# A change to a kernel

A Trainium2 kernel in Tile for eight cores. Each change is traced through the code before it is run; then its result is given, and at the end why.

## The inputs

From the reference program:

~~~python
D_MODEL = 2048
BATCH = 1
SEQ = 256
DEPTH = 2
GRID_W = 64
CTX_LEN = 256
N_MIXERS = 2
N_ATTN_LAYERS = (DEPTH + N_MIXERS - 1) // N_MIXERS
N_FOURIER_LAYERS = DEPTH // N_MIXERS
HEAD_DIM = 64
VALUE_DIM = 2 * HEAD_DIM
N_HEADS = D_MODEL // VALUE_DIM
Q_WIDTH = N_HEADS * 2 * HEAD_DIM
ATTN_WIDTH = N_HEADS * VALUE_DIM
ATTN_SCALE = HEAD_DIM ** -0.5
Q_BLOCK = 128
ROPE_THETA = 10000.0
ROPE_FREQS = HEAD_DIM // 4
FOURIER_GROUPS = 8
FOURIER_WIDTH = D_MODEL
FOURIER_GROUP_DIM = FOURIER_WIDTH // FOURIER_GROUPS
FFN_HIDDEN = ((8 * D_MODEL // 3 + 255) // 256) * 256
RMS_EPS = 1e-6
kernel_name = 'hybrid_diffattn_fnet_dit_trunk'
_drawn_inputs = setup_float32
def setup_float32(seed: int = 0) -> dict:
    key = jax.random.key(0)
    ks = jax.random.split(key, 16)
    nrm = jax.random.normal
    D = D_MODEL
    return {
        'x': nrm(ks[0], (BATCH, SEQ, D), jnp.float32),
        'c': nrm(ks[1], (BATCH, D), jnp.float32),
        'ctx': nrm(ks[2], (BATCH, CTX_LEN, D), jnp.float32),
        'c_ctx': nrm(ks[3], (D,), jnp.float32),
        'mod_w': nrm(ks[4], (DEPTH, D, 6 * D), jnp.float32) * (0.5 * D ** -0.5),
        'mod_b': 0.01 * nrm(ks[5], (DEPTH, 6 * D), jnp.float32),
        'norm_g': 1.0 + 0.05 * nrm(ks[6], (DEPTH, 4, D), jnp.float32),
        'ffn_w_gu': nrm(ks[7], (DEPTH, D, 2 * FFN_HIDDEN), jnp.float32) * D ** -0.5,
        'ffn_w_down': nrm(ks[8], (DEPTH, FFN_HIDDEN, D), jnp.float32) * FFN_HIDDEN ** -0.5,
        'attn_w_qkv': nrm(ks[9], (N_ATTN_LAYERS, D, 2 * Q_WIDTH + ATTN_WIDTH), jnp.float32) * D ** -0.5,
        'attn_w_o': nrm(ks[10], (N_ATTN_LAYERS, ATTN_WIDTH, D), jnp.float32) * ATTN_WIDTH ** -0.5,
        'attn_lambda': 0.1 * nrm(ks[11], (N_ATTN_LAYERS, 4, HEAD_DIM), jnp.float32),
        'attn_subln_g': 1.0 + 0.05 * nrm(ks[12], (N_ATTN_LAYERS, VALUE_DIM), jnp.float32),
        'four_w_in': nrm(ks[13], (N_FOURIER_LAYERS, D, FOURIER_WIDTH), jnp.float32) * D ** -0.5,
        'four_w_out': nrm(ks[14], (N_FOURIER_LAYERS, FOURIER_WIDTH, D), jnp.float32) * FOURIER_WIDTH ** -0.5,
    }
def setup_float32(seed=0):
    import zlib
    import numpy as np
    out = dict(_drawn_inputs(seed))
    spreads = {}
    factors = {}
    for name, (base, spread) in spreads.items():
        noise = np.random.default_rng([zlib.crc32(name.encode()), seed]).standard_normal(out[name].shape)
        drawn = base * np.exp(spread * noise) if base else spread * noise
        out[name] = __import__('jax').numpy.asarray(drawn.astype(out[name].dtype))
    for name, factor in factors.items():
        out[name] = (out[name] * factor).astype(out[name].dtype)
    return out
def setup_inputs():
    return {k: jnp.asarray(v).astype(jnp.bfloat16) for k, v in setup_float32(0).items()}
~~~

## The kernel

This version passes the check below. Parts that the changes do not touch are left out, as marked.

~~~python
import math
from contextlib import ExitStack
import numpy as np
import ml_dtypes
from concourse import mybir
import concourse.bass as bass
D = 2048
EPS = 1e-6
GROUPS = [list(range(8))]
def input_shard_spec():
    c = ("core_a", "core_b", "hbm")
    return {
# ... lines 13 to 19 left out
    bf = ml_dtypes.bfloat16
# ... lines 21 to 44 left out
def kernel(tc, ins, outs):
    nc = tc.nc
    bf = mybir.dt.bfloat16
# ... lines 48 to 50 left out
    AX = mybir.AxisListType
# ... lines 52 to 70 left out
    with ExitStack() as es:
        wp = es.enter_context(tc.sbuf_pool(name="w", bufs=7))
        cp = es.enter_context(tc.sbuf_pool(name="c", bufs=1))
        wk = es.enter_context(tc.sbuf_pool(name="wk", bufs=2))
        ap_ = es.enter_context(tc.sbuf_pool(name="act", bufs=1))
        pm = es.enter_context(tc.psum_pool(name="pm", bufs=8))
        es.enter_context(tc.manual_schedule())
        def wtile():
            return wp.tile([128, 16, 256], bf, name="w8", tag="w8")
        inflight = []
        def load(t, src, on=None, eng=None):
# ... lines 82 to 88 left out
        def dyn(src, c, s, lo, n):
            return src.rearrange("(k p) (s c) -> p k s c", p=128, c=c)[:, :, s, bass.ds(pid * (c // 8) + lo, n)]
        def load_k(w, src, on=None, parts=4):
            n = 16 // parts
            return [load(w[:, i * n : i * n + n], src[:, i * n : i * n + n], on if i == 0 else None) for i in range(parts)]
        def warm(n):
            ps = pm.tile([128, 384], f32, name="warm", tag="ps")
            for _ in range(n):
                nc.tensor.matmul(ps[:], lhsT=ident, rhs=cst[:], start=True, stop=True)
        def pe_tr(dst, src):
            nc.tensor.transpose(dst, src, ident)
# ... lines 100 to 112 stand in the diff
            nsent[0] += 1
            inc = cc.remote_dma_broadcast_einops(dst, src, remote_sem=sem, repeat="R p f -> S p R f")
            gate(cc.last_trigger, on)
            cc.wait_inc(sem, inc, acquire=[dst])
        xin = wk.tile([128, 1024], bf, name="xin", tag="k2", bufs=4)
        dummy = cp.tile([1, 2], f32, name="dummy")
        nc.vector.memset(dummy[:], 0.0)
        nc.scalar.activation(dummy[:, 0:1], dummy[:, 1:2], ACT.Square)
        for w, nm, eng, pd in ((0, "x", None, pid), (1, "ctx", nc.scalar, pida)):
            for hf in range(2):
                load(xin[64 * hf + 32 * w : 64 * hf + 32 * w + 32, :],
                     ins[nm][0, bass.ds(pd * 32, 32), 1024 * hf : 1024 * hf + 1024], eng=eng)
        modw = {}
        def load_mod(i, s, on=None, parts=4):
            modw[i, s] = wtile()
            return load_k(modw[i, s], dyn(ins["mod_w"][i], 2048, s, 0, 256), on, parts)
# ... lines 129 to 150 left out
        nc.vector.scalar_tensor_tensor(junk[:, 512:1024], xin[:, 512:1024], 1.0, xin[:, 512:1024], ALU.mult, ALU.mult,
                                       accum_out=ss[:, 1:2])
# ... lines 153 to 179 left out
        xpay = [wk.tile([128, 2, 8, 32], bf, name=f"xpay{w}", tag="k1", bufs=8) for w in range(2)]
# ... lines 181 to 183 left out
        def mod_thunks(i, s):
            ps = pm.tile([128, 2, 2], f32, name="mod_ps", tag="ps")
            w = modw[i, s]
            def mm(q, k):
                nc.tensor.matmul(ps[:, q, :], lhsT=w[:, k, 128 * q : 128 * q + 128], rhs=cT[:, k::16],
                                 start=(k == 0), stop=(k == 15))
            return ps, [lambda q=q, k=k: mm(q, k) for q in range(2) for k in range(16)]
        def mod_mm(i, s):
            ps, th = mod_thunks(i, s)
            for f in th:
                f()
            return ps
        def mod_scale(dst, i, s, gi, j=0, ps=None):
            ps = ps if ps is not None else mod_mm(i, s)
            t = cp.tile([128, 2], f32, name=f"ms{i}{s}{j}")
            nc.vector.scalar_tensor_tensor(t[:], ps[:, :, j], 1.0, b_own(i, s), ALU.add, ALU.add)
            nc.vector.scalar_tensor_tensor(dst, t[:], SQD, g_own(i, gi), ALU.mult, ALU.mult)
            return ps
        def mod_shift(dst, i, s, ps=None):
            ps = ps if ps is not None else mod_mm(i, s)
            return ps, nc.vector.tensor_tensor(dst, ps[:, :, 0], b_own(i, s), ALU.add)
        def mod_gate(i, s, gi, ps=None):
            a = cp.tile([128, 2], f32, name=f"gate{i}{s}")
            ps = ps if ps is not None else mod_mm(i, s)
            t = cp.tile([128, 2], f32, name=f"mg{i}{s}")
            nc.vector.tensor_tensor(t[:], ps[:, :, 0], b_own(i, s), ALU.add)
            nc.vector.scalar_tensor_tensor(a[:], t[:], SQD, g_own(i, gi), ALU.mult, ALU.mult)
            return a
        def weave(main, small, every=1, at=0):
            o, it = [], iter(small)
            for i, f in enumerate(main):
                o.append(f)
                if i >= at and (i - at) % every == 0:
                    g = next(it, None)
                    if g is not None:
                        o.append(g)
            return o + list(it)
        pay0 = cp.tile([128, 8], f32, name="pay0")
        p_sc = mod_scale(pay0[:, 0:2], 0, 1, 0)
        mod_scale(pay0[:, 4:6], 0, 1, 0, j=1, ps=p_sc)
        p_sh, _ = mod_shift(pay0[:, 2:4], 0, 0)
        last0 = nc.vector.tensor_tensor(pay0[:, 6:8], p_sh[:, :, 1], b_own(0, 0), ALU.add)
        wq, wk_, wv = wtile(), wtile(), wtile()
        qkv = ins["attn_w_qkv"][0]
        wqs = dyn(qkv, 2048, 0, 0, 256)
        load(wq[:, 0:4], wqs[:, 0:4], xready)
        load(wq[:, 4:8], wqs[:, 4:8], last0)
        load(wq[:, 8:12], wqs[:, 8:12])
        load(wq[:, 12:16], wqs[:, 12:16])
        rope = ap_.tile([128, 2, 256], f32, name="rope", tag="rv")
        load(rope[:], rope_d[:, :, :])
# ... lines 235 to 242 stand in the diff
        send(xacv, xpay[1][:].rearrange("p h j t -> p (h j t)"), on=dk[0])
        load_k(wv, dyn(qkv, 2048, 2, 0, 256))
        xown = ap_.tile([128, 2, 256], bf, name="xown")
        for t in range(2):
            load(xown[:, t, :], ins["x"][0, 128 * t : 128 * t + 128, bass.ds(pid * 256, 256)])
        lamt = cp.tile([128, 256], bf, name="lamt")
        load(lamt[:], ins["attn_lambda"].rearrange("a b c -> (a b c)").partition_broadcast(128))
        for s in (4, 3, 2):
# ... lines 251 to 259 stand in the diff
            tiles = []
            for m in range(0, 6, 2):
                w = wtile()
                for j in range(2):
                    mm = m + j
                    n = 128 if mm < 5 else 64
                    for r0_ in (0, 4):
                        load(w[0:n, 8 * j + r0_ : 8 * j + r0_ + 4, :],
# ... lines 268 to 276 stand in the diff
            d = dst[:, c, :].rearrange("p (r t) -> p r t", r=8)
            sc, sh = m0[:, R, col + q : col + q + 1], m0[:, R, col + 2 + q : col + 3 + q]
            if eng == 0:
                nc.vector.tensor_scalar(d, src, sc, sh, ALU.mult, ALU.add)
            else:
                nc.scalar.activation(d, src, ACT.Identity, scale=sc, bias=sh)
        for c in range(16):
            h_chunk(1 if c % 3 == 2 else 0, hTl, xal, c, 0)
        qp = pm.tile([128, 2, 256], f32, name="qp", tag="ps")
        kp = pm.tile([128, 2, 256], f32, name="kp", tag="ps")
# ... lines 287 to 294 left out
        def rope_apply(ps, raw, dst, sc):
# ... lines 296 to 298 left out
            t1 = wk.tile([128, 2, 256], f32, name="t1", tag="k2", bufs=4)
            t2 = wk.tile([128, 2, 256], f32, name="t2", tag="k2", bufs=4)
            nc.vector.scalar_tensor_tensor(t1[:], ps[:], sc, rope[:, 0:1, :].to_broadcast([128, 2, 256]), ALU.mult, ALU.mult)
            nc.vector.tensor_tensor(t2[:], rp[:], rope[:, 1:2, :].to_broadcast([128, 2, 256]), ALU.mult)
            nc.vector.tensor_tensor(dst, t1[:], t2[:], ALU.add)
        kT = ap_.tile([128, 2, 512], bf, name="kT")
        qT = ap_.tile([128, 2, 256], bf, name="qT", tag="qu")
        for k in range(16):
            head_mm(qp, wq, hTl, k)
        rawq = rope_raw(qp, ASCL)
        rmsb = wk.tile([128, 8], bf, name="rmsb")
        nc.vector.tensor_copy(rmsb[:], rmsall[:, :, 0])
        rbp = pm.tile([128, 8, 32], f32, name="rbp", tag="ps")
        for R in range(8):
            nc.tensor.matmul(rbp[:, R, :], lhsT=rmsb[:, R : R + 1].to_broadcast([128, 128]), rhs=ident[:, 0:32],
# ... lines 314 to 322 stand in the diff
                rope_apply(qp, rawq, qT[:], ASCL)
            head_mm(kp, wk_, hTl, k)
        for c in range(16):
            h_chunk(1 if c % 3 == 2 else 0, hTc, xacv, c, 4)
        rawk = rope_raw(kp, 1.0)
        lprod = cp.tile([128, 2, 64], f32, name="lprod")
        lam4 = lamt[:].rearrange("p (a b d) -> p a b d", a=2, b=2)
        nc.vector.tensor_tensor(lprod[:], lam4[:, :, 0, :], lam4[:, :, 1, :], ALU.mult)
        lsum = cp.tile([128, 2], f32, name="lsum")
        nc.vector.reduce_sum(lsum[:], lprod[:], AX.X)
        lexp = cp.tile([128, 2], f32, name="lexp")
# ... lines 334 to 346 left out
        oready = []
# ... lines 348 to 365 left out
                p = wk.tile([128, 512], bf, name=f"p{c}", tag="k1", bufs=8)
# ... lines 367 to 399 left out
        def at_n(T, op, orr):
            on = wk.tile([128, 2, 128], bf, name="on", tag="s5", bufs=12)
# ... lines 402 to 407 left out
        def flat(t):
            return t.rearrange("p a b -> p (a b)")
# ... lines 410 to 430 left out
        nc.scalar.activation(V[:, 2:4, :], vp1[:], ACT.Copy)
        tpo = pm.tile([128, 2, 2, 128], bf, name="tpo", tag="ps")
        for q in range(2):
            for t in range(2):
                pe_tr(tpo[:, q, t, :], xown[:, t, 128 * q : 128 * q + 128])
# ... lines 436 to 451 stand in the diff
        xx = wk.tile([128, 2, 256], bf, name="xx")
        nc.gpsimd.tensor_tensor(xx[:], xb[:], xb[:], ALU.mult)
        def run(mms, hooks=None):
            for i, f in enumerate(mms):
                if hooks and i in hooks:
                    hooks[i]()
                f()
            if hooks and len(mms) in hooks:
                hooks[len(mms)]()
        def proj(parts):
            yp = [pm.tile([128, 128], f32, name="yp", tag="ps") for _ in range(2)]
            n = len(parts)
            def mm(idx, q):
                w, mv = parts[idx]
                nc.tensor.matmul(yp[q][:], lhsT=w[:, 128 * q : 128 * q + 128], rhs=mv, start=(idx == 0), stop=(idx == n - 1))
            return yp, [lambda i=i, q=q: mm(i, q) for i in range(n) for q in range(2)]
        twos = cp.tile([128, 1], bf, name="twos")
# ... lines 469 to 477 stand in the diff
                self.xx1 = wk.tile([128, 2, 256], bf, name="xx")
                self.h = [dict(), dict()]
                self.r1b = wk.tile([128, 1, 256], bf, name="r1b")
                self.sy = wk.tile([128, 2], f32, name="sy")
                self.ry = wk.tile([128, 2], bf, name="ry")
                self.r1 = wk.tile([128, 2], bf, name="r1")
                nc.gpsimd.memset(self.hN[:, :, 129:130], 0.0)
            def small(self, nm):
                return wk.tile([128, 2, 128], bf, name=nm, tag="s5", bufs=12)
# ... lines 487 to 495 stand in the diff
                for j, (sq, v) in enumerate(parts):
                    for q in range(2):
                        nc.tensor.matmul(stp[:, j : j + 1], lhsT=sq[:, q, :], rhs=v, start=(q == 0), stop=(q == 1))
                stb = wk.tile([128, n], f32, name=nm)
                return stp, stb
# ... lines 501 to 513 stand in the diff
                stp, stb = self.sums("st2", [(self.xx[:, :, 128 * T : 128 * T + 128], ones[:, 0:1]),
                                             (d["zz"], ones[:, 0:1]), (d["xz"], twos[:])])
                nc.vector.tensor_copy(stb[:], stp[:])
                send(sta[:, self.idx, T, :, 1:4], stb[:])
            def b1a(self, T):
                d = self.h[T]
                nc.vector.reduce_sum(self.sy[:, T : T + 1], sta[:, self.idx, T, :, 0], AX.X)
                nc.gpsimd.tensor_tensor(self.ry[:, T : T + 1], self.sy[:, T : T + 1], mhalf[:, 0:1], ALU.pow)
            def b1b(self, T):
                d = self.h[T]
                d["ryb"] = wk.tile([128, 1, 128], bf, name="ryb")
                bp = pm.tile([128, 128], f32, name="bp", tag="ps")
                nc.tensor.matmul(bp[:], lhsT=self.ry[:, T : T + 1].to_broadcast([128, 128]), rhs=ident, start=True, stop=True)
                nc.vector.tensor_copy(d["ryb"][:, 0, :], bp[:])
            def b2a(self, a=0, b=2):
                h = slice(a, b)
                S = wk.tile([128, 2, 3], f32, name="S")[:, h]
                nc.vector.reduce_sum(S, sta[:, self.idx, h, :, 1:4].rearrange("p t r s -> p t s r"), AX.X)
                qy = wk.tile([128, 2], f32, name="qy")[:, h]
                nc.vector.reciprocal(qy, self.sy[:, h])
                e = wk.tile([128, 2], f32, name="e")[:, h]
                nc.vector.tensor_tensor(e, self.ry[:, h], S[:, :, 2], ALU.mult)
                nc.vector.tensor_tensor(qy, S[:, :, 1], qy, ALU.mult)
                nc.vector.scalar_tensor_tensor(e, S[:, :, 0], D * EPS, e, ALU.add, ALU.add)
                nc.vector.tensor_tensor(e, e, qy, ALU.add)
                nc.gpsimd.tensor_tensor(self.r1[:, h], e, mhalf[:, h], ALU.pow)
            def b2b(self, a=0, b=2):
                bp = pm.tile([128, 256], f32, name="bp", tag="ps")
                for T in range(a, b):
# ... lines 543 to 548 stand in the diff
                zv = zbuf[:, T].rearrange("p r (q t) -> p (r q) t", q=2)
                t = {}
                CG = [slice(0, 2), slice(2, 4), slice(4, 8), slice(8, 12), slice(12, 16)]
                def mul(g):
                    n = CG[g].stop - CG[g].start
                    t[g] = wk.tile([128, n, 128], bf, name="tt", tag="k1", bufs=8)
# ... lines 555 to 570 stand in the diff
            def late(self, T):
# ... lines 572 to 583 stand in the diff
                return v.rearrange("p (a t) -> p a t", a=2)[:, :, 0:128]
# ... lines 585 to 598 stand in the diff
                nc.vector.scalar_tensor_tensor(a[0:n, :], g[0:n, :], bias[0:n, 0:1], sg[0:n, :], ALU.add, ALU.mult)
# ... lines 600 to 608 stand in the diff
            run([lambda m=m, k=k, s=s: mm(b3[m], m, k, s, 0, 129, k == 0, False)
                 for k in range(16) for m in range(3) for s in range(2)], hooks0)
            n = 0
            for m in range(3):
                run([lambda k=k, s=s: mm(b3[m], m, k, s, 130, 258, False, k == 15)
                     for k in range(16) for s in range(2)], hooks1[m])
                if m > 0:
                    evac(m - 1, b3[m - 1])
                    early[m - 1]()
            evac(2, b3[2])
# ... lines 619 to 625 stand in the diff
            return [(dn[m // 2][0 : MW[m], 8 * (m % 2) + R, :], hall[m][0 : MW[m], R, 128 * T : 128 * T + 128])
                    for m in ms for R in range(8)]
# ... lines 628 to 634 stand in the diff
        y1, mms = proj(wo_parts(1))
        c0 = P1.c(0)
        run(mms, {10: lambda: (P1.s1(0), P1.s1b(0)), 28: lambda: (P1.s2(0), P1.shift_vec())})
        P1.a(1, y1)
        P1.b1a(0)
# ... lines 640 to 699 stand in the diff
        def fin_T(t0, t1, hooks={}):
            up = pm.tile([128, 2, t1 - t0], f32, name="up", tag="ps")
            for k in range(16):
                if k in hooks:
                    hooks[k]()
                for q in range(2):
                    nc.tensor.matmul(up[:, q, :], lhsT=fin[:, k, 128 * q : 128 * q + 128], rhs=P2.hN[:, k, t0:t1],
                                     start=(k == 0 and q == 0), stop=(k == 15 and q == 1), skip_group_check=True)
            return up
        def fin_u(T, up):
            ts = slice(128 * T, 128 * T + 128)
            ur = wk.tile([128, 2, 128], f32, name="ur", tag="k1", bufs=8)
            nc.vector.tensor_tensor(ur[:], up[:, :, 0:128], P2.r1b[:, :, ts].to_broadcast([128, 2, 128]), ALU.mult)
            for q in range(2):
                nc.vector.tensor_scalar(uT[:, q, ts], ur[:, q, :], fbias[:, q : q + 1], None, ALU.add)
        def fin_v(T):
            ts = slice(128 * T, 128 * T + 128)
            vps = [pm.tile([128, 256], f32, name="vps", tag="ps") for _ in range(2)]
            for j in range(2):
                for q in range(2):
                    nc.tensor.matmul(vps[j][:], lhsT=uT[:, q, ts], rhs=dft[:, q, 256 * j : 256 * j + 256],
                                     start=(q == 0), stop=(q == 1))
            nc.scalar.activation(vb[:, T, 0:256], vps[0][:], ACT.Copy)
# ... lines 723 to 744 stand in the diff
            n = 0
            for t in range(2):
                for part, mat in ((0, 0), (1, 2)):
                    for m in range(2):
                        nc.tensor.matmul(fp[:, m, :], lhsT=vb[:, t, 256 * part + 128 * m : 256 * part + 128 * m + 128],
                                         rhs=dft[:, t, 256 * mat + 128 * K : 256 * mat + 128 * K + 128],
                                         start=(n == 0), stop=(n == 7), skip_group_check=True)
                        n += 1
            if K == 0:
                nc.scalar.activation(fT[K][:], fp[:], ACT.Copy)
# ... lines 755 to 770 stand in the diff
        y1, mms = proj(fo_parts(1))
        c0 = P3.c(0)
        run(mms, {10: lambda: (P3.s1(0), P3.s1b(0)), 28: lambda: (P3.s2(0), P3.shift_vec())})
        P3.a(1, y1)
        P3.b1a(0)
# ... lines 776 to 807 stand in the diff
            for j in range(2):
# ... lines 809 to 850 stand in the diff
~~~

## The check

Each version is built for the chip and then run in the instruction-level simulator with its race detector on. The run must end, and the outputs must be finite and agree with the reference within bounds. A version can fail by a data race, a semaphore race, a deadlock, NaN or inf, wrong values, a read of memory that it has not written, or a refusal by the build. The simulator fills memory that was never written with NaN and refuses most reads of bytes that still belong to an earlier tile. Tile gives a tile its slot at its first write; tiles of one tag take their slots in the order in which the code first writes them, while other ready work may be reordered; a deadlock over slots is found when the kernel is built. The race detector takes semaphore waits and drains, with what follows from them, as order. Queue order serves between TensorE's matmuls and transposes, except in the row-tile case below; on another engine it does not order a compute instruction's write after an earlier compute instruction's read, whatever the distance. It also counts as data races, when nothing orders them, two engines on one PSUM bank and 32-partition quadrant, reads included; two matmuls from different row tiles of one tiling mode into one bank and quadrant; and two Pool instructions in which different Q7 cores both read or both write the same 16 partitions, the cores being counted from each operand's start partition. A wait on an engine's compute instruction covers its earlier compute instructions. Most reads of SBUF or PSUM bytes last written under another tensor's name are refused, padding included.

## Change 1, to the kernel above

~~~diff
--- before.py
+++ after.py
@@ -100,13 +100,14 @@
         HB = [ap_.tile([128, 2, 8, 256], bf, name=f"hb{j}") for j in range(3)]
         hall = [HB[m // 2][:, m % 2] for m in range(6)]
         zbuf = ap_.tile([128, 2, 8, 256], bf, name="zbuf")
+        xbuf = ap_.tile([128, 8, 512], bf, name="xbuf")
         sta = cp.tile([128, 4, 2, 8, 4], f32, name="sta")
         mm_ = cp.tile([128, 4, 8, 8], f32, name="mm_")
         m0, m1, m2, m3 = [mm_[:, j] for j in range(4)]
         rmsall = cp.tile([128, 8, 1], f32, name="rmsall")
         cc = es.enter_context(tc.collective(
             replica_groups=GROUPS,
-            shared_outs=[b[:] for b in HB] + [zbuf[:], sta[:], mm_[:], rmsall[:]], sems=50))
+            shared_outs=[b[:] for b in HB] + [zbuf[:], xbuf[:], sta[:], mm_[:], rmsall[:]], sems=56))
         nsent = [0]
         def send(dst, src, on=None):
             sem = cc.sems[nsent[0]]
@@ -235,8 +236,9 @@
         dk = load_k(wk_, dyn(qkv, 2048, 1, 0, 256))
         xal = HB[1][:].rearrange("p a r f -> p (a r f)").rearrange("p (r f) -> p r f", r=8)
         xacv = HB[2][:].rearrange("p a r f -> p (a r f)").rearrange("p (r f) -> p r f", r=8)
-        hTc = wtile()
-        nc.gpsimd.memset(hTc[:, 0, 0:1], 0.0)
+        hTc, hTl = wtile(), wtile()
+        for w in (hTc, hTl):
+            nc.gpsimd.memset(w[:, 0, 0:1], 0.0)
         send(xal, xpay[0][:].rearrange("p h j t -> p (h j t)"))
         send(m0, pay0[:])
         send(rmsall[:], rms0[:])
@@ -251,9 +253,15 @@
             load_mod(0, s)
         wo = wtile()
         load_k(wo, ins["attn_w_o"][0].rearrange("(k p) n -> p k n", p=128))
-        def load_gu(i, lo, n, s, on=None):
-            w = ap_.tile([128, 16, n], bf, name=f"gu{lo}", tag=f"gu{lo}", bufs=2)
-            load_k(w, dyn(ins["ffn_w_gu"][i], 5632, s, lo, n), on, parts=8 if lo == 0 else 4)
+        def load_gu(i, s, on=None):
+            w = ap_.tile([128, 16, 384], bf, name="gu0", tag="gu0", bufs=2)
+            load_k(w, dyn(ins["ffn_w_gu"][i], 5632, s, 0, 384), on, parts=8)
+            return w
+        def load_gu_hi(i, on=None):
+            w = ap_.tile([128, 16, 640], bf, name="gu384", tag="gu384")
+            load_k(w[:, :, 0:320], dyn(ins["ffn_w_gu"][i], 5632, 0, 384, 320), on)
+            load_k(w[:, :, 384:640], dyn(ins["ffn_w_gu"][i], 5632, 1, 384, 256))
+            load_k(w[:, :, 320:384], dyn(ins["ffn_w_gu"][i], 5632, 1, 640, 64), parts=1)
             return w
         def load_dn(i):
             src = ins["ffn_w_down"][i].rearrange("(R h) n -> R h n", R=8)
@@ -268,9 +276,8 @@
                              src[r0_ : r0_ + 4, 128 * mm : 128 * mm + n, :].rearrange("R p n -> p R n"))
                 tiles.append(w)
             return tiles
-        gu0 = [[load_gu(0, 0, 384, s) for s in range(2)], []]
-        gu1 = [[], []]
-        hTl = ap_.tile([128, 16, 256], bf, name="hTl", tag="xT", bufs=2)
+        gu0 = [[load_gu(0, s) for s in range(2)], None]
+        gu1 = [[], None]
         def h_chunk(eng, dst, srcv, c, col):
             R, q = c // 2, c % 2
             src = srcv[:, :, 32 * c : 32 * c + 32]
@@ -314,9 +321,9 @@
                              start=True, stop=True)
         rmst = wk.tile([128, 8, 32], bf, name="rmst")
         nc.vector.tensor_copy(rmst[:], rbp[:])
-        xT = ap_.tile([128, 16, 256], bf, name="xT0", tag="xT", bufs=2)
+        gx = ap_.tile([128, 16, 256], bf, name="gx")
         for c in range(16):
-            nc.gpsimd.tensor_tensor(xT[:, c, :].rearrange("p (r t) -> p r t", r=8), xal[:, :, 32 * c : 32 * c + 32],
+            nc.gpsimd.tensor_tensor(gx[:, c, :].rearrange("p (r t) -> p r t", r=8), xal[:, :, 32 * c : 32 * c + 32],
                                     rmst[:], ALU.mult)
         for k in range(16):
             if k == 4:
@@ -436,16 +443,16 @@
         at_a(U[2])
         o0 = at_o(U[0:2])
         at_a(U[3])
+        p4 = mod_mm(0, 4)
+        pay1 = cp.tile([128, 4], f32, name="pay1")
+        mod_scale(pay1[:, 0:2], 0, 4, 2, ps=p4)
+        send(m1[:, :, 0:2], pay1[:, 0:2])
         at_n(0, *o0)
         o1 = at_o(U[2:4])
-        p4 = mod_mm(0, 4)
         p3 = mod_mm(0, 3)
         at_n(1, *o1)
-        load_mod(0, 5, oready[1])
-        pay1 = cp.tile([128, 4], f32, name="pay1")
-        mod_scale(pay1[:, 0:2], 0, 4, 2, ps=p4)
         mod_shift(pay1[:, 2:4], 0, 3, ps=p3)
-        send(m1[:, :, 0:4], pay1[:])
+        send(m1[:, :, 2:4], pay1[:, 2:4])
         A1 = mod_gate(0, 2, 1)
         xb = wk.tile([128, 2, 256], bf, name="xb")
         nc.vector.tensor_copy(xb[:], tpo[:].rearrange("p q t j -> p q (t j)"))
@@ -469,9 +476,10 @@
         nc.vector.memset(twos[:], 2.0)
         W = {1: 6, 3: 6}
         class Passage:
-            def __init__(self, idx, A, xb, xx, xT, mall):
-                self.idx, self.A, self.xb, self.xx, self.xT, self.mall = idx, A, xb, xx, xT, mall
-                self.x1 = ap_.tile([128, 16, 256], bf, name=f"x1_{idx}", tag="xT", bufs=2)
+            def __init__(self, idx, A, sc, xb, xx, mall):
+                self.idx, self.A, self.xb, self.xx, self.mall = idx, A, xb, xx, mall
+                self.AG = wk.tile([128, 2], f32, name="AG")
+                nc.vector.tensor_tensor(self.AG[:], A[:], sc, ALU.mult)
                 self.hN = ap_.tile([128, 16, 260], bf, name=f"h_{idx}", tag="hN", bufs=1)
                 self.hc = [slice(0, 128), slice(130, 258)]
                 self.xb1 = wk.tile([128, 2, 256], bf, name="xb")
@@ -487,9 +495,12 @@
             def a(self, T, yp):
                 d = self.h[T]
                 d["z"], d["sq"] = self.small("z"), self.small("sq")
+                d["zg"] = self.small("zg")
                 for q in range(2):
                     nc.scalar.activation(d["sq"][:, q, :], yp[q][:], ACT.Square)
-                    self.zi = nc.vector.tensor_scalar(d["z"][:, 1 - q, :], yp[1 - q][:], self.A[:, 1 - q : 2 - q], None, ALU.mult)
+                    self.zi = nc.vector.tensor_scalar(d["zg"][:, 1 - q, :], yp[1 - q][:], self.AG[:, 1 - q : 2 - q], None, ALU.mult)
+                for q in range(2):
+                    nc.scalar.activation(d["z"][:, q, :], yp[q][:], ACT.Copy, scale=self.A[:, q : q + 1])
             def sums(self, nm, parts):
                 n = len(parts)
                 stp = pm.tile([128, 3], f32, name="stp", tag="ps")
@@ -501,13 +512,13 @@
             def s1(self, T):
                 d = self.h[T]
                 stp, stb = self.sums("st1", [(d["sq"], ones[:, 0:1])])
-                nc.vector.tensor_scalar(stb[:], stp[:, 0:1], D * EPS / 8, None, ALU.add)
+                self.st1 = nc.vector.tensor_scalar(stb[:], stp[:, 0:1], D * EPS / 8, None, ALU.add)
                 send(sta[:, self.idx, T, :, 0:1], stb[:])
-                send(zbuf[:, T], flat(d["z"][:]))
+                send(zbuf[:, T], flat(d["zg"][:]))
             def s1b(self, T):
                 d = self.h[T]
                 d["zz"], d["xz"] = self.small("zz"), self.small("xz")
-                nc.vector.tensor_tensor(d["zz"][:], d["z"][:], d["z"][:], ALU.mult)
+                nc.scalar.activation(d["zz"][:], d["z"][:], ACT.Square)
                 nc.vector.tensor_tensor(d["xz"][:], d["z"][:], self.xb[:, :, 128 * T : 128 * T + 128], ALU.mult)
             def s2(self, T):
                 d = self.h[T]
@@ -543,6 +554,12 @@
                     nc.tensor.matmul(bp[:, 128 * T : 128 * T + 128], lhsT=self.r1[:, T : T + 1].to_broadcast([128, 128]),
                                      rhs=ident, start=True, stop=True)
                 nc.vector.tensor_copy(self.r1b[:, 0, 128 * a : 128 * b], bp[:, 128 * a : 128 * b])
+            def base(self, src, c):
+                sc = self.mall[:, c // 2, c % 2 : c % 2 + 1]
+                if c % 2 == 0:
+                    nc.vector.tensor_scalar(gx[:, c, :], src(c), sc, None, ALU.mult)
+                else:
+                    nc.scalar.activation(gx[:, c, :], src(c), ACT.Copy, scale=sc)
             def c(self, T):
                 ts = slice(128 * T, 128 * T + 128)
                 hc = self.hc[T]
@@ -555,16 +572,8 @@
                     nc.vector.tensor_tensor(t[g][:], zv[:, CG[g], :],
                                             self.h[T]["ryb"][:].to_broadcast([128, n, 128]), ALU.mult)
                 def add(g):
-                    nc.vector.tensor_tensor(self.x1[:, CG[g], ts], self.xT[:, CG[g], ts], t[g][:], ALU.add)
-                def gain(g):
-                    for c in range(CG[g].start, CG[g].stop):
-                        sc = self.mall[:, c // 2, c % 2 : c % 2 + 1]
-                        if c in (0, 2, 4, 8, 12):
-                            nc.vector.tensor_scalar(self.hN[:, c, hc], self.x1[:, c, ts], sc, None, ALU.mult)
-                        else:
-                            nc.scalar.activation(self.hN[:, c, hc], self.x1[:, c, ts], ACT.Copy, scale=sc)
-                order = [(mul, 0), (mul, 1), (add, 0), (gain, 0), (add, 1), (mul, 2), (gain, 1), (add, 2), (mul, 3),
-                         (gain, 2), (add, 3), (mul, 4), (gain, 3), (add, 4), (gain, 4)]
+                    nc.vector.tensor_tensor(self.hN[:, CG[g], hc], gx[:, CG[g], ts], t[g][:], ALU.add)
+                order = [(mul, 0), (mul, 1), (add, 0), (add, 1), (mul, 2), (mul, 3), (add, 2), (mul, 4), (add, 3), (add, 4)]
                 return [lambda f=f, g=g: f(g) for f, g in order]
             def shift_vec(self):
                 nc.vector.tensor_copy(self.hN[:, :, 128].rearrange("p (r q) -> p r q", q=2), self.mall[:, :, 2:4])
@@ -572,12 +581,21 @@
                 ts = slice(128 * T, 128 * T + 128)
                 d = self.h[T]
                 t = self.small("zr")
-                nc.vector.tensor_tensor(t[:], d["z"][:], d["ryb"][:].to_broadcast([128, 2, 128]), ALU.mult)
-                nc.vector.tensor_tensor(self.xb1[:, :, ts], self.xb[:, :, ts], t[:], ALU.add)
-                nc.vector.tensor_tensor(self.xx1[:, :, ts], self.xb1[:, :, ts], self.xb1[:, :, ts], ALU.mult)
+                nc.gpsimd.tensor_tensor(t[:], d["z"][:], d["ryb"][:].to_broadcast([128, 2, 128]), ALU.mult)
+                nc.gpsimd.tensor_tensor(self.xb1[:, :, ts], self.xb[:, :, ts], t[:], ALU.add)
+            def late_xx(self):
+                nc.scalar.activation(self.xx1[:], self.xb1[:], ACT.Square)
+            def late_send(self):
+                for q in range(2):
+                    send(xbuf[:, :, 256 * q : 256 * q + 256], self.xb1[:, q, :])
+        def xsrc(c):
+            return xbuf[:, c // 2, 256 * (c % 2) : 256 * (c % 2) + 256]
+        def gsrc(c):
+            return gx[:, c, :]
         MW = [128, 128, 128, 128, 128, 64]
         def gate_up(P, gu, hooks0, hooks1, early, extra, after):
             hN = P.hN
+            glo, ghi = gu
             def two(v):
                 return v.rearrange("p (a t) -> p a t", a=2)
             def gtok(v):
@@ -585,14 +603,15 @@
             def evac(m, ps):
                 n = MW[m]
                 bias = wk.tile([128, 3], f32, name="bias", tag="bias", bufs=4)
-                for s in range(2):
-                    nc.vector.tensor_copy(bias[0:n, s : s + 1], ps[s][0:n, 128:129])
+                pg, pu = (ps[0][0:n], ps[1][0:n]) if m < 5 else (ps[0][0:64], ps[0][64:128])
+                nc.vector.tensor_copy(bias[0:n, 0:1], pg[:, 128:129])
+                nc.vector.tensor_copy(bias[0:n, 1:2], pu[:, 128:129])
                 nc.vector.tensor_scalar(bias[0:n, 2:3], bias[0:n, 0:1], 0.5, None, ALU.mult)
                 g, u = [wk.tile([128, 256], f32, name="gq", tag="k1", bufs=8) for _ in range(2)]
-                nc.vector.tensor_tensor(two(g[0:n]), gtok(ps[0][0:n]), two(P.r1b[0:n, 0, :]), ALU.mult)
+                nc.vector.tensor_tensor(two(g[0:n]), gtok(pg), two(P.r1b[0:n, 0, :]), ALU.mult)
                 sg = wk.tile([128, 256], bf, name="sg", tag="k1", bufs=8)
                 nc.scalar.activation(sg[0:n, :], g[0:n, :], ACT.Tanh, scale=0.5, bias=bias[0:n, 2:3])
-                nc.vector.tensor_tensor(two(u[0:n]), gtok(ps[1][0:n]), two(P.r1b[0:n, 0, :]), ALU.mult)
+                nc.vector.tensor_tensor(two(u[0:n]), gtok(pu), two(P.r1b[128 - n : 128, 0, :]), ALU.mult)
                 hid = ap_.tile([128, 256], bf, name="hid", tag="hid", bufs=3)
                 nc.vector.tensor_scalar(sg[0:n, :], sg[0:n, :], 0.5, 0.5, ALU.mult, ALU.add)
                 a = wk.tile([128, 256], f32, name="ga", tag="k1", bufs=8)
@@ -600,9 +619,13 @@
                 P.hi = nc.vector.scalar_tensor_tensor(hid[0:n, :], u[0:n, :], bias[0:n, 1:2], a[0:n, :], ALU.add, ALU.mult)
                 send(hall[m][0:n], hid[0:n, :])
             def mm(ps, m, k, s, t0, t1, first, last):
-                n, off = MW[m], 128 * (m % 3)
-                nc.tensor.matmul(ps[s][0:n, t0:t1], lhsT=gu[m // 3][s][:, k, off : off + n], rhs=hN[:, k, t0:t1],
-                                 start=first, stop=last, skip_group_check=True)
+                if m < 3:
+                    w = glo[s][:, k, 128 * m : 128 * m + 128]
+                elif m < 5:
+                    w = ghi[:, k, 384 * s + 128 * (m - 3) : 384 * s + 128 * (m - 3) + 128]
+                else:
+                    w = ghi[:, k, 256:384]
+                nc.tensor.matmul(ps[s][:, t0:t1], lhsT=w, rhs=hN[:, k, t0:t1], start=first, stop=last, skip_group_check=True)
             def banks():
                 return [pm.tile([128, 260], f32, name="gp", tag="ps") for _ in range(2)]
             b3 = [banks() for _ in range(3)]
@@ -619,7 +642,7 @@
             for m in range(3, 6):
                 ps = banks()
                 run(weave([lambda k=k, s=s: mm(ps, m, k, s, 0, 258, k == 0, k == 15)
-                           for k in range(16) for s in range(2)], extra[m - 3]))
+                           for k in range(16) for s in range(2 if m < 5 else 1)], extra[m - 3]))
                 evac(m, ps)
                 after[m - 3]()
         def dn_parts(dn, T, ms=range(6)):
@@ -628,7 +651,9 @@
         nop = lambda: None
         def wo_parts(T):
             return [(wo[:, 2 * R + h, :], HB[0][:, T, R, 128 * h : 128 * h + 128]) for R in range(8) for h in range(2)]
-        P1 = Passage(1, A1, xb, xx, xT, m1)
+        P1 = Passage(1, A1, pay1[:, 0:2], xb, xx, m1)
+        for c in range(16):
+            P1.base(gsrc, c)
         y0, mms = proj(wo_parts(0))
         run(mms)
         P1.a(0, y0)
@@ -640,60 +665,67 @@
         warm(2)
         P1.b1b(0)
         P1.s1(1)
-        gu0[1] = [load_gu(0, 384, 320, s, (P1.zi, None)[s]) for s in range(2)]
+        gu0[1] = load_gu_hi(0, P1.st1)
         dn0 = load_dn(0)
+        load_mod(1, 1)
+        load_mod(0, 5)
+        load_mod(1, 0)
         fin = wtile()
         load_k(fin, ins["four_w_in"][0].rearrange("(k p) n -> p k n", p=128))
         dft = ap_.tile([128, 2, 768], bf, name="dft")
         load(dft[:], dft_d[:, :, :])
-        load_mod(1, 1)
         warm(W[1])
-        run(c0[:10])
+        run(c0[:7])
         P1.b1a(1)
         P1.s1b(1)
-        run(c0[10:])
+        run(c0[7:])
         def h1a():
             P1.b1b(1)
             run(P1.c(1))
-            P1.b2a()
-        def h1b():
             P1.late(0)
             P1.late(1)
+            P1.b2a()
         pay2 = cp.tile([128, 4], f32, name="pay2")
-        A2p, A2t = mod_thunks(0, 5)
-        A2 = []
-        gate_up(P1, gu0, {14: lambda: P1.s2(1), 44: h1a}, [None, {31: P1.b2b}, {31: h1b}],
-                [nop, lambda: load_mod(1, 0, P1.hi)], [[], A2t, []],
-                [nop, lambda: (A2.append(mod_gate(0, 5, 3, A2p)), load_mod(1, 2, P1.hi)), nop])
-        A2 = A2[0]
-        gu1[0].append(load_gu(1, 0, 384, 0, P1.hi))
-        P2 = Passage(2, A2, P1.xb1, P1.xx1, P1.x1, m2)
+        nothing = [[], [], []]
+        gate_up(P1, gu0, {14: lambda: P1.s2(1), 32: h1a}, [None, {31: P1.b2b}, None],
+                [P1.late_send, nop], nothing, [P1.late_xx, nop, nop])
         y0, mm0 = proj(dn_parts(dn0, 0))
         y1, mm1 = proj(dn_parts(dn0, 1))
         scp, sct = mod_thunks(1, 1)
-        shp, sht = mod_thunks(1, 0)
-        run(weave(mm0[:64] + mm1[:32], sct + sht, at=24))
+        run(weave(mm0[:64], sct, at=16))
         mod_scale(pay2[:, 0:2], 1, 1, 0, ps=scp)
-        mod_shift(pay2[:, 2:4], 1, 0, ps=shp)
-        send(m2[:, :, 0:4], pay2[:])
+        send(m2[:, :, 0:2], pay2[:, 0:2])
+        A2p, A2t = mod_thunks(0, 5)
+        run(weave(mm1[:32], A2t))
+        A2 = mod_gate(0, 5, 3, A2p)
+        P2 = Passage(2, A2, pay2[:, 0:2], P1.xb1, P1.xx1, m2)
+        load_mod(1, 2)
+        load_mod(1, 4)
+        gu1[0].append(load_gu(1, 0))
         run(mm0[64:])
         P2.a(0, y0)
+        for c in range(16):
+            P2.base(xsrc, c)
+        shp, sht = mod_thunks(1, 0)
         c0 = P2.c(0)
         def p2a():
             P2.b1b(0)
-            run(c0[:7])
-        run(mm1[32:],
-            {11: lambda: (P2.s1(0), P2.s1b(0), gu1[0].append(load_gu(1, 0, 384, 1, P2.zi))), 28: lambda: (P2.s2(0), P2.shift_vec(), P2.b1a(0)),
-             50: p2a})
+            run(c0[:4])
+        def p2s():
+            mod_shift(pay2[:, 2:4], 1, 0, ps=shp)
+            send(m2[:, :, 2:4], pay2[:, 2:4])
+        run(weave(mm1[32:], sht, at=16),
+            {11: lambda: (P2.s1(0), P2.s1b(0)), 28: lambda: (P2.s2(0), P2.b1a(0)), 86: p2s, 90: p2a})
         P2.a(1, y1)
         P2.s1(1)
-        run(c0[7:10])
+        run(c0[4:7])
         P2.s1b(1)
-        run(c0[10:])
+        P2.shift_vec()
+        run(c0[7:])
         fout = wtile()
-        load_k(fout, ins["four_w_out"][0].rearrange("(k p) n -> p k n", p=128), P2.zi)
-        load_mod(1, 4)
+        load_k(fout, ins["four_w_out"][0].rearrange("(k p) n -> p k n", p=128), P2.st1)
         load_mod(1, 3)
+        gu1[0].append(load_gu(1, 1))
         uT = ap_.tile([128, 2, 256], bf, name="uT", tag="qu")
         vb = ap_.tile([128, 2, 512], bf, name="vb", tag="rv")
         fbias = cp.tile([128, 2], f32, name="fbias")
@@ -723,22 +755,29 @@
             nc.vector.tensor_copy(vb[:, T, 256:512], vps[1][:])
         c1 = P2.c(1)
         P2.b1a(1)
-        up0 = fin_T(0, 129, {4: lambda: P2.s2(1), 8: lambda: P2.b2a(0, 1)})
+        up0 = fin_T(0, 129, {8: lambda: P2.s2(1), 10: lambda: P2.b2a(0, 1)})
+        P2.late(0)
         P2.b1b(1)
-        run(c1[:7])
+        run(c1[:4])
         B1p, B1t = mod_thunks(1, 2)
         run(B1t)
         P2.b2b(0, 1)
         nc.vector.tensor_copy(fbias[:], up0[:, :, 128])
-        run(c1[7:12])
+        run(c1[4:7])
         P2.b2a(1, 2)
-        run(c1[12:])
+        run(c1[7:])
+        P2.late(1)
         fin_u(0, up0)
         up1 = fin_T(130, 258, {14: lambda: P2.b2b(1, 2)})
+        P2.late_xx()
+        P2.late_send()
         fin_v(0)
         fin_u(1, up1)
         fin_v(1)
         B1 = mod_gate(1, 2, 1, B1p)
+        pay3 = cp.tile([128, 4], f32, name="pay3")
+        mod_scale(pay3[:, 0:2], 1, 4, 2)
+        send(m3[:, :, 0:2], pay3[:, 0:2])
         fT = [ap_.tile([128, 2, 128], bf, name=f"fT{t}", tag=f"of{t}") for t in range(2)]
         for K in range(2):
             fp = pm.tile([128, 2, 128], f32, name="fp", tag="ps")
@@ -755,16 +794,14 @@
             else:
                 fready = nc.vector.tensor_copy(fT[K][:], fp[:])
             send(HB[0][:, K], flat(fT[K][:]))
-        gu1[1].append(load_gu(1, 384, 320, 0, fready))
-        P2.late(0)
-        P2.late(1)
-        pay3 = cp.tile([128, 4], f32, name="pay3")
-        mod_scale(pay3[:, 0:2], 1, 4, 2)
+        gu1[1] = load_gu_hi(1, fready)
+        P3 = Passage(3, B1, pay3[:, 0:2], P2.xb1, P2.xx1, m3)
+        for c in range(16):
+            P3.base(xsrc, c)
         mod_shift(pay3[:, 2:4], 1, 3)
-        send(m3[:, :, 0:4], pay3[:])
+        send(m3[:, :, 2:4], pay3[:, 2:4])
         def fo_parts(T):
             return [(fout[:, 2 * R + m, :], HB[0][:, T, R, 128 * m : 128 * m + 128]) for R in range(8) for m in range(2)]
-        P3 = Passage(3, B1, P2.xb1, P2.xx1, P2.x1, m3)
         y0, mms = proj(fo_parts(0))
         run(mms)
         P3.a(0, y0)
@@ -776,32 +813,35 @@
         warm(2)
         P3.b1b(0)
         P3.s1(1)
-        gu1[1].append(load_gu(1, 384, 320, 1, P3.zi))
         load_mod(1, 5)
         dn1 = load_dn(1)
         warm(W[3])
-        run(c0[:10])
+        run(c0[:7])
         P3.b1a(1)
         P3.s1b(1)
-        run(c0[10:])
+        run(c0[7:])
         def h3a():
             P3.b1b(1)
             run(P3.c(1))
+            P3.late(0)
+            P3.late(1)
             P3.b2a()
         B2p, B2t = mod_thunks(1, 5)
         b2h = cp.tile([128, 2, 2], bf, name="b2h")
         def b2_vec(B2):
             nc.vector.tensor_copy(b2h[:, 0, :], B2[:])
             nc.vector.tensor_tensor(b2h[:, 1, :], B2[:], b2h[:, 0, :], ALU.subtract)
-        xnat = wtile()[:].rearrange("p a b -> p (a b)").rearrange("p (t n) -> p t n", t=2)
-        def nat(t):
-            for c0 in (0, 8):
-                tq = pm.tile([128, 8, 128], bf, name="tq", tag="ps")
-                for c in range(8):
-                    pe_tr(tq[:, c, :], P3.x1[:, c0 + c, 128 * t : 128 * t + 128])
-                nc.vector.tensor_copy(xnat[:, t, 128 * c0 : 128 * c0 + 1024], flat(tq[:]))
-        gate_up(P3, gu1, {14: lambda: P3.s2(1), 44: h3a}, [None, {31: P3.b2b}, None], [nop, nop], [[], B2t, []],
-                [lambda: nat(0), lambda: (nat(1), b2_vec(mod_gate(1, 5, 3, B2p))), nop])
+        def nat():
+            tq = pm.tile([128, 2, 2, 128], bf, name="tq", tag="ps")
+            for t in range(2):
+                for q in range(2):
+                    pe_tr(tq[:, t, q, :], P3.xb1[:, q, 128 * t : 128 * t + 128])
+            xo = wk.tile([128, 2, 256], bf, name="xo", tag="k1", bufs=8)
+            nc.vector.tensor_copy(xo[:], tq[:].rearrange("p t q j -> p t (q j)"))
+            for t in range(2):
+                send(xbuf[:, :, 256 * t : 256 * t + 256], xo[:, t, :])
+        gate_up(P3, gu1, {14: lambda: P3.s2(1), 32: h3a}, [None, {31: P3.b2b}, None], [nop, nop], [[], B2t, []],
+                [nat, lambda: b2_vec(mod_gate(1, 5, 3, B2p)), nop])
         gb = wk.tile([128, 256], f32, name="gb", tag="k1", bufs=8)
         gp = pm.tile([128, 256], f32, name="gbp", tag="ps")
         for q in range(2):
@@ -809,42 +849,47 @@
                 nc.tensor.matmul(gp[:, 128 * q : 128 * q + 128], lhsT=b2h[:, j, q : q + 1].to_broadcast([128, 128]),
                                  rhs=ident, start=(j == 0), stop=(j == 1))
         nc.vector.tensor_copy(gb[:], gp[:])
-        yl = [pm.tile([128, 256], f32, name="yl", tag="ps") for _ in range(2)]
-        def last_mm(T, ms):
-            for m in ms:
-                for R, (w, hd) in enumerate(dn_parts(dn1, T, [m])):
-                    nc.tensor.matmul(yl[T][:], lhsT=hd, rhs=w, start=(m == 0 and R == 0), stop=(m == 5 and R == 7),
-                                     skip_group_check=True)
-        def last_y(T):
-            sq = wk.tile([128, 256], bf, name="sql", tag="s5", bufs=12)
-            ssl = wk.tile([128, 1], f32, name="ssl")
-            nc.scalar.activation(sq[:], yl[T][:], ACT.Square, accum_out=ssl[:])
-            zn = wk.tile([128, 256], bf, name="zn", tag="s5", bufs=12)
-            nc.vector.tensor_tensor(zn[:], yl[T][:], gb[:], ALU.mult)
-            send(sta[:, 0, T, :, 0:1], ssl[:])
-            send(zbuf[:, T], zn[:])
+        yl = [[pm.tile([128, 128], f32, name="yl", tag="ps") for q in range(2)] for T in range(2)]
+        def last_mm(T, ms, qs=(0, 1)):
+            for q in qs:
+                for m in ms:
+                    for R, (w, hd) in enumerate(dn_parts(dn1, T, [m])):
+                        nc.tensor.matmul(yl[T][q][:], lhsT=hd, rhs=w[:, 128 * q : 128 * q + 128], start=(m == 0 and R == 0),
+                                         stop=(m == 5 and R == 7), skip_group_check=True)
+        lss = [wk.tile([128, 2], f32, name="lss") for T in range(2)]
+        def last_y(T, q):
+            sq = wk.tile([128, 128], bf, name="sql", tag="s5", bufs=12)
+            nc.scalar.activation(sq[:], yl[T][q][:], ACT.Square, accum_out=lss[T][:, q : q + 1])
+            zn = wk.tile([128, 128], bf, name="zn", tag="s5", bufs=12)
+            nc.vector.tensor_tensor(zn[:], yl[T][q][:], gb[:, 128 * q : 128 * q + 128], ALU.mult)
+            if q == 1:
+                send(sta[:, 0, T, :, 0:2], lss[T][:])
+            send(zbuf[:, T, :, 128 * q : 128 * q + 128], zn[:])
         def last_out(T):
             S = wk.tile([128, 1], f32, name="Sf")
-            nc.vector.reduce_sum(S[:], sta[:, 0, T, :, 0], AX.X)
+            nc.vector.reduce_sum(S[:], sta[:, 0, T, :, 0:2], AX.XY)
             nc.vector.tensor_scalar(S[:], S[:], D * EPS, None, ALU.add)
             ry = wk.tile([128, 1], f32, name="ryf")
             nc.gpsimd.tensor_tensor(ry[:], S[:], mhalf[:, 0:1], ALU.pow)
-            for hf in range(2):
-                ob = wk.tile([128, 1024], bf, name="ob", tag="k2", bufs=4)
-                zv = flat(zbuf[:, T, 4 * hf : 4 * hf + 4, :])
-                xv = xnat[:, T, 1024 * hf : 1024 * hf + 1024]
-                if hf == 0:
-                    nc.vector.scalar_tensor_tensor(ob[:], zv, ry[:], xv, ALU.mult, ALU.add)
-                else:
-                    tm = wk.tile([128, 1024], bf, name="tm", tag="k2", bufs=4)
-                    nc.scalar.activation(tm[:], zv, ACT.Copy, scale=ry[:])
-                    nc.vector.tensor_tensor(ob[:], tm[:], xv, ALU.add)
-                nc.sync.dma_start(out=out[0, 128 * T : 128 * T + 128, 1024 * hf : 1024 * hf + 1024], in_=ob[:])
+            zt = zbuf[:, T]
+            for q in range(2):
+                zq = zt[:, :, 128 * q : 128 * q + 128]
+                nc.vector.tensor_scalar(zq, zq, ry[:], None, ALU.mult)
+            for g in range(4):
+                ob = wk.tile([128, 2, 256], bf, name="ob", tag="k1", bufs=8)
+                eng = nc.gpsimd if g == 3 else nc.vector
+                eng.tensor_tensor(ob[:], zt[:, 2 * g : 2 * g + 2, :], xbuf[:, 2 * g : 2 * g + 2, 256 * T : 256 * T + 256],
+                                  ALU.add)
+                (nc.sync, nc.scalar)[g % 2].dma_start(out=out[0, 128 * T : 128 * T + 128, 512 * g : 512 * g + 512],
+                                                      in_=flat(ob[:]))
         last_mm(0, range(4))
         last_mm(1, range(2))
         last_mm(0, range(4, 6))
-        last_y(0)
-        last_mm(1, range(2, 6))
+        last_y(0, 0)
+        last_y(0, 1)
+        last_mm(1, range(2, 6), (0,))
+        last_y(1, 0)
         last_out(0)
-        last_y(1)
+        last_mm(1, range(2, 6), (1,))
+        last_y(1, 1)
         last_out(1)
~~~

### Trace

1. Hunks in order.
- New `xbuf` [128,8,512], added to `shared_outs`; `sems` 50→56.
- `hTl` moves to tag `w8`.
- `load_gu` is narrowed; `load_gu_hi` packs 640 columns in tag `gu384`, one slot.
- `xT`/`x1` go; `gx` comes.
- The m1, m2 and m3 sends are split in two.
- `Passage` gains `AG`, `zg`, `base`, `late_xx`, `late_send`; `zz` moves to scalar and `late` to Pool.
- `evac`/`mm` fold m=5 into one bank.
- The mod and weight loads are reordered; P2/P3 setup moves.
- `nat` sends through `xbuf`; the tail splits `yl` by q, uses `AX.XY`, and scales `zbuf` in place.

2. Semaphore count: does 56 suffice? Printed sends: 4 at the start and 2 for m1. Each passage makes 2·2 in `s1` and 2·1 in `s2`, so 18 for three. `evac` makes 12; m2 and m3 make 4. `late_send` makes 2·2, fT 2, `nat` 2, and the tail 2 `sta` + 4 `zbuf`. Total 54. The attention output into `HB[0]` is sent in left-out lines; `HB[0][:, T, R, ...]` suggests one per T, giving 56. The old code then made 45 of 50. The total fits, but the hidden count cannot be read.

3. Packed weights. `w[:, :, 0:320]` holds gate columns 384..703, `320:384` up columns 640..703, `384:640` up columns 384..639. m=3 reads 0:128 and 384:512; m=4 reads 128:256 and 512:640; m=5 reads `ghi[:, k, 256:384]`, 64 gate columns then 64 up. The source ends at 640+64=704=5632/8. No column is missed.

4. m=5 evacuation: `pu = ps[0][64:128]` meets `P.r1b[128 - n : 128]`, so both inputs start at partition 64, and the output at 0. Only one input is in PSUM. `r1b` is a broadcast, equal on all partitions, so the upper half serves. `ps[1]` of m=5 is never written nor read; a tile takes its slot at first write, so it holds none.

5. Algebra: old hN was (x + z·ry)·g. New: `gx` = x·g, `zg` = y·A·g through `AG`, hN = gx + zg·ryb. `AG` uses the core's own `pay` columns 0:2, and `base` uses `mall[:, c // 2, c % 2]`, the same gains gathered. The residual uses ungained `z` in `late`. The statistics `zz`, `xz` use `z` as well. The values agree up to bf16 rounding.

6. Cross-core write-after-read on `xbuf`: may core A's P2 `late_send` land while core B still runs `P2.base(xsrc, c)`? A's source `xb1` needs `late(1)`, hence `ryb` for T=1, hence `b1a(1)` over all eight `sta` parts. B sends its part from `s1(1)`, whose `stb` is a VectorE op after B's even `base` chunks, and waits on the matmul over `sq`, a ScalarE op of `P2.a(1)` issued after the odd chunks. A wait on an engine's compute instruction covers its earlier compute instructions. Both engines' reads therefore precede B's send, and A's write follows it. `nat` has the same chain through P3's `s1(1)`.

7. `zbuf` across passages: P2's `s1(0)` follows `proj(dn_parts(...))`, which needs `hall` from every core, sent after each core's `c`. P3 follows the fT exchange, the tail another `hall` exchange. In the tail `zq` is scaled in place per T after its sends are acquired; each T and q half is sent once. That is ordered.

8. `w8`, 7 slots. Visible order: mod (0,1),(0,0), wq, wk_, wv, hTc, hTl, which is seven. Then (0,4),(0,3) follow the first two's release, (0,2) and wo follow the q/k/v matmuls, none of which needs those later loads. At `load_dn(0)`: three dn tiles, (1,1),(0,5),(1,0), fin: seven, with wo already consumed. (1,2),(1,4) come after (1,1) and (0,5) are consumed; even if they took dn0's slots instead, `mm0[64:]` and `mm1[32:]` wait on neither. fout, (1,3), (1,5) and dn1 come after those uses. No cycle appears.

9. Other tags. `s5`, 12 slots: sq, zg, z, zz, xz, zr per T is 12 per passage, so in P2 and P3 each reuse falls on the preceding passage's finished tile. `xb`, two slots: P3's `xb1` replaces P1's, whose last readers are P2's. `gu384`, one slot: `load_gu_hi(1, fready)` follows P1's gate_up. `k1`: `ob`, `xo` are 1 KiB like `xpay`, `gq`; `gb` plus eight `ob` rotate. `hN`, one slot: P3's constructor follows all `fin_T` matmuls.

10. PSUM. P2 stretch: yp 4, `shp` 1, `stp`, `bp`: seven of eight. gate_up: b3 holds 6, plus `stp` or `bp`. The tail: four `yl`, one `gbp`. `mod_mm(0, 4)` now precedes `at_n(0, *o0)`, while `o0` and `tpo` live; the tiles of `at_o`/`at_a` are in left-out lines, so that count cannot be completed.

11. In `Passage.a`, ScalarE and VectorE read `yp` tiles crosswise, then ScalarE reads both again. Could two engines meet on one bank? Each `yp` is its own tile and bank, and the framework serializes same-bank pairs of engines.

12. Hook indices: `weave(mm1[32:], sht, at=16)` has 64+32=96 entries; sht ends by position 80; `p2s` at 86 and `p2a` at 90 come after. `shift_vec` reads m2 columns 2:4 after `p2s`; `fin_T` reads column 128 later. In P1, `late` at hook 32 precedes `late_send` after evac(0), and `late_xx` precedes P2's `s2`.

13. Pool operands: `late` and the g=3 add are SBUF bf16, starting at partition 0, so each Q7 core keeps its own partitions. `late(T)` needs `ryb`, written by `b1b(T)` before it.

14. Tail values: `lss` columns q=0,1 are summed with ranks by `AX.XY` over `sta[:, 0, T, :, 0:2]`. `nat` puts token rows at `256 * t`, feature q·128+j, matching `zt[:, 2 * g : 2 * g + 2, :]`. `yl[T][q]` starts at m=0, R=0 and stops at m=5, R=7 in its own bank.

15. Space: xT's two 8 KiB slots go, `xbuf` and `gx` add 8 KiB each; `gu384` is 20 KiB either way. Growth is a few bytes.

16. Weighing: no certain fault. The riskiest access is the repeated remote write of `xbuf`, closed by the `sta` send in `s1(1)` following both engines' `base` reads. The residual doubts are the unseen send count and the attention PSUM count. The forecast is a pass.

Verdict before the run: it passes the check (chance of passing: 80 in 100).

### Result

The version passed the check.

## Why change 1 passed

A near version deadlocked:

~~~text
concourse.bass_interp.DeadlockException: Deadlock detected!
Tile w8_319 (needed by I-320, InstDMACopy from kernel.py::82) is waiting for a slot of tag 'w8' (without tag= or offset=, a tile's tag is its name) of pool 'w' (bufs=7); all of that tag's slots are held by w8_272, w8_273, w8_274, w8_285, w8_304, w8_309, w8_314.
If the tiles on a line above must be live at the same time, raise bufs= for their tag or give some of them another tag.
Core 0, ins I-321, InstDMACopy from kernel.py::82 deadlocked waiting for instruction I-320, InstDMACopy from kernel.py::82 to start in instruction I-321
[cut]
~~~

From that version to this one:

~~~diff
--- before.py
+++ after.py
@@ -237,6 +237,7 @@
         xal = HB[1][:].rearrange("p a r f -> p (a r f)").rearrange("p (r f) -> p r f", r=8)
         xacv = HB[2][:].rearrange("p a r f -> p (a r f)").rearrange("p (r f) -> p r f", r=8)
-        hTc = wtile()
-        nc.gpsimd.memset(hTc[:, 0, 0:1], 0.0)
+        hTc, hTl = wtile(), wtile()
+        for w in (hTc, hTl):
+            nc.gpsimd.memset(w[:, 0, 0:1], 0.0)
         send(xal, xpay[0][:].rearrange("p h j t -> p (h j t)"))
         send(m0, pay0[:])
@@ -278,5 +279,4 @@
         gu0 = [[load_gu(0, s) for s in range(2)], None]
         gu1 = [[], None]
-        hTl = wtile()
         def h_chunk(eng, dst, srcv, c, col):
             R, q = c // 2, c % 2
~~~

The tight place is the seven-slot tag `w8`. Tile gives a tile its slot at its first write, and slots go in the order in which the code writes. `hTc, hTl = wtile(), wtile()` with `nc.gpsimd.memset(w[:, 0, 0:1], 0.0)` gives `hTl` a write before the loads of `load_mod(0, s)` and `wo`. Those loads can therefore wait for earlier tiles: the q matmuls `head_mm(qp, wq, hTl, k)` already own `hTl`, run, and free `wq`.

In the near version `hTl = wtile()` stood after those loads and had no memset, so its first write was in `h_chunk(...)`. The message says that `w8_319` waits while seven tiles hold the tag. Likely `w8_272`, `w8_273`, `w8_274` are `wq`, `wk_`, `wv`; `w8_285` is `hTc`; `w8_304`, `w8_309`, `w8_314` are the three `load_mod(0, s)` tiles; and `w8_319` is `wo`. `wo` then needs a slot that the q matmuls would free, those need `hTl`, and `hTl` comes after `wo`. The rule is the check's own statement on first writes, and the message confirms the full tag. The near fault was found at the build, so nothing reached a chip.

The trace in hindsight. The forecast was right. Step 8 decided it: it puts `hTl` seventh, before the (0,4) load, and finds that no q/k/v matmul needs a later load. It does not quote the memset that puts `hTl` before that load, and step 16 names `xbuf` as the riskiest access instead of this slot order. Step 8's order is wrong in one place: it follows the `wtile()` calls, but by first writes `wv`, whose `load_k(wv, ...)` stands after the two memsets, comes after `hTc` and `hTl`, so in that list `hTl` is sixth and `wv` seventh. The seven tiles are the same, so its conclusion holds. Recounted: 54 printed sends, 96 woven entries, 12 `s5` tiles per passage, 20 KiB for `gu384`. Step 2's total of 56 guesses two sends in left-out lines, step 10's attention count rests on left-out lines, and step 8 takes the first two loads from them too. The pass settles, for the simulator, the doubts of steps 2 and 10.

To carry over. When a tile moves into a tag whose slots are all in use, find its first write, not its `wtile()` call, and check that no tile written earlier must wait for a slot that only this tile's readers can free.
